# A change to a kernel

A Trainium2 kernel in raw Bass. Each change is traced through the code before it is run; then its result is given, and at the end why.

## The inputs

From the reference program:

~~~python
D_MODEL = 1024
BATCH = 1
SEQ = 512
DEPTH = 1
CHUNK = 64
EPS = 1e-6
POOL_WINDOWS = (2, 4, 8, 16)
POOL_WIDTH = D_MODEL
POOL_GROUP = POOL_WIDTH // len(POOL_WINDOWS)
LRU_WIDTH = D_MODEL
LRU_BLOCKS = 16
LRU_BLOCK = LRU_WIDTH // LRU_BLOCKS
CONV_WIDTH = 4
LRU_C = 8.0
SB_HEADS = 8
SB_HEAD_DIM = 128
SB_WIDTH = SB_HEADS * SB_HEAD_DIM
Q_BLOCK = 128
N_BRANCH = 3
IN_COLS = POOL_WIDTH + LRU_WIDTH + 3 * SB_WIDTH + N_BRANCH * D_MODEL
D_FF = ((8 * D_MODEL + 3 * 256 - 1) // (3 * 256)) * 256
DEPTH_2 = 2
ROPE_THETA = 10000.0
NORM_EPS = 1e-6
F32 = jnp.float32
SSM_HEAD_DIM = 64
SSM_HEADS = D_MODEL // SSM_HEAD_DIM
SSM_INNER = SSM_HEADS * SSM_HEAD_DIM
SSM_STATE = 128
SSM_GROUPS = 2
SSM_CONV_CH = SSM_INNER + 2 * SSM_GROUPS * SSM_STATE
DIFF_HEAD_DIM = 64
DIFF_HEADS = D_MODEL // (2 * DIFF_HEAD_DIM)
DIFF_WIDTH = DIFF_HEADS * 2 * DIFF_HEAD_DIM
EVEN_SIZES = (SSM_INNER, SSM_CONV_CH, SSM_HEADS, DIFF_WIDTH, DIFF_WIDTH, DIFF_WIDTH)
S5_WIDTH = D_MODEL // 2
def setup_inputs(seed=0):
    out = dict(first_inputs(seed))
    for name, value in second_inputs(seed + 1).items():
        if name != "x":
            out[name + "_2"] = value
    return out
def setup_inputs(seed=0):
    import zlib
    import numpy as np
    out = dict(_drawn_inputs(seed))
    spreads = {}
    factors = {'norm_mix': 2.905,
     'b_gate': 8.0,
     'b_rg': 8.0,
     'b_ig': 8.0,
     'q_norm': 8.0,
     'k_norm': 8.0,
     'norm_ffn': 3.538,
     'norm_mix_2': 6.0,
     'ev_conv_b_2': 21.839,
     'ev_d_skip_2': 200.0,
     'ev_gate_norm_2': 32.447,
     'ev_subln_2': 36.679,
     'od_lam_re_2': 64.0,
     'od_lam_im_2': 42.28,
     'od_log_step_2': 49.848,
     'od_b_re_2': 60.496,
     'od_b_im_2': 56.696,
     'od_c_re_2': 59.36,
     'od_c_im_2': 57.288,
     'od_d_skip_2': 49.288,
     'od_b_glu_2': 200.0,
     'od_q_norm_2': 47.436,
     'od_kv_norm_2': 47.797,
     'norm_ffn_2': 7.887,
     'norm_final_2': 191.746}
    for name, (base, spread) in spreads.items():
        noise = np.random.default_rng([zlib.crc32(name.encode()), seed]).standard_normal(out[name].shape)
        drawn = base * np.exp(spread * noise) if base else spread * noise
        out[name] = jnp.asarray(drawn.astype(out[name].dtype))
    for name, factor in factors.items():
        out[name] = (out[name] * factor).astype(out[name].dtype)
    return out
~~~

## The kernel

This version passes the check below. Parts that the changes do not touch are left out, as marked.

~~~python
from contextlib import ExitStack
from itertools import chain
import numpy as np
import concourse.bass as bass
from concourse import mybir
F32 = mybir.dt.float32
F32R = mybir.dt.float32r
I32 = mybir.dt.int32
ALU = mybir.AluOpType
ACT = mybir.ActivationFunctionType
AX = mybir.AxisListType
P = 128
S = 512
D = 1024
KT = D // P
# ... lines 16 to 22 left out
NS = 5
# ... lines 24 to 59 left out
    + tiles_of("od_in") + tiles_of("uq") + tiles_of("uk") + tiles_of("uv") + tiles_of("glu")
# ... lines 61 to 83 left out
def last_panel(name, t=-1):
    return PARTS[name, t % STAGE[name][0]][-1][0]
# ... lines 86 to 100 left out
TAPS = 4
CH = S // TAPS
# ... lines 103 to 127 left out
TWO_PI = 2.0 * np.pi
ONE_TURN = float(np.nextafter(np.float32(TWO_PI), np.float32(0)))
# ... lines 130 to 132 left out
MAGIC = 1.5 * 2.0**23
# ... lines 134 to 172 left out
        self.eng, self.sem, self.count = eng, sem, 0
# ... lines 174 to 178 left out
    for _ in range(n):
# ... lines 180 to 182 left out
    ends, at = [], 0
# ... lines 184 to 186 left out
    done, at = {}, 0
# ... lines 188 to 194 left out
def build(nc, xt, weights, vectors, late, consts, masks, w_gates, positions, out):
    ctx = ExitStack()
    with ctx:
        def sb(name, shape, dt=F32):
            return ctx.enter_context(nc.sbuf_tensor(name, shape, dt))
        def sem(name):
            return ctx.enter_context(nc.semaphore(name))
        X = sb("X", [P, KT, S])
# ... lines 203 to 209 left out
        T = sb("T", [P, 4, S])
        ACC = sb("ACC", [P, S])[:]
        SQ = sb("SQ", [P, S])[:]
        R = sb("R", [P, S])[:]
        small = sb("small", [P, 256])
        cols = sb("cols", [P, 24])
        RT = cols[:, 0:4]
# ... lines 217 to 226 left out
        ps = ctx.enter_context(nc.psum_tensor("ps", [P, 8, S], F32))
        def vec(name, i=0, n=1):
            at = VCOL[name][0] + i
            return V_[:, at:at + n]
        def con(name, rows=slice(0, P)):
            at, n = CCOL[name]
            return C_[rows, at:at + n]
        def mask(name):
            at, n = MCOL[name]
            return CR[:, at:at + n]
# ... lines 237 to 244 left out
        def area(at, *shape):
            n = int(np.prod(shape))
            assert at + n <= ARENA, (at, n)
            return shaped(A[:, at:at + n], shape)
        def rounded(at, n=S):
# ... lines 250 to 253 left out
        def parts_at(hi, lo, step_hi=S, step_lo=S):
# ... lines 255 to 258 left out
        VN = area(8192, 2, ST, S)
# ... lines 260 to 267 left out
        SQH = [area(XC_AT, S), area(XC_AT + S, S)]
# ... lines 269 to 285 left out
        XDT = area(XDT_AT, ST, D)
        TRI = [0, 512, 896, 1152, 1280]
        GM = area(GM_AT, 2, TRI[4])
        CS = area(CS_AT, TRI[4])
# ... lines 290 to 296 left out
        VD = [area(at + 4 * S, ST, 2 * P) for at in QV_AT]
        COS, SIN = area(27648, S), area(28160, S)
        POS, ANG, ANG2 = area(24576, S), area(25088, S), area(25600, S)
        EX = area(18432, 4, S)
# ... lines 301 to 305 left out
        OD = area(0, 10, S)
        GS = area(0, 4, S)
        UU = area(5120, 16, CH)
        DIRECT = area(7168, 16, TAPS, 32)
        BW_AT = 9216
        BW = area(BW_AT, 2, 16, P)
# ... lines 312 to 317 stand in the diff
        RQ = area(19968, S)
        LATE_ = area(22528, NL)
        QR = area(22528, 2, S)
        BB = area(24240, 2, 16, TAPS, 16)
# ... lines 322 to 328 stand in the diff
        YC = parts_at(13312, 13312 + 2048)
        YD = parts_at(5120, 7168)
        def h_tile(i):
            return H32[:, i // 8, i % 8, :]
        def four(t):
            return t.rearrange("p (q k) -> p q k", q=4)
        def by_tap(t):
# ... lines 336 to 348 stand in the diff
            at = LCOL[name][0] + i
            return LATE_[:, at:at + n]
        DTN = small[:, 64:128].rearrange("p (t h) -> p t h", t=ST)
# ... lines 352 to 359 stand in the diff
        w_hi_ready = [sem(f"w_hi_ready{i}") for i in range(NS)]
        w_ready = [sem(f"w_ready{i}") for i in range(NS)]
# ... lines 362 to 370 left out
        s_small, s_od = sem("small_ready"), sem("od_ready")
# ... lines 372 to 393 left out
        s_ang, s_sin = sem("angles_ready"), sem("sines_ready")
        s_qc, s_vd, s_rot, s_rotf, s_roped = (sem("qk_copied"), sem("v_copied"), sem("rotated"), sem("rotated_read"),
                                              sem("roped"))
        s_sc, s_mx, s_ex, s_pn, s_tr, s_pt, s_dv, s_osq, s_os, s_orms, s_or, s_osp, s_og, s_yb = (
# ... lines 398 to 400 left out
        s_s5p, s_s5a, s_s5t, s_s5w, s_bu, s_buf, s_tab, s_tabx, s_hs, s_ys, s_s5z = (
            sem("s5_params"), sem("s5_params_act"), sem("s5_turned"), sem("s5_in_weights"), sem("bu_ready"),
            sem("bu_read"), sem("table_angles"), sem("tables_ready"), sem("scans_ready"), sem("s5_out_ready"),
            sem("s5_zeroed"))
        s_s5b, s_s5c, s_tapped, s_direct, s_hre, s_him = (
# ... lines 406 to 412 stand in the diff
        block = ctx.enter_context(nc.Block())
        def r(ap):
# ... lines 415 to 437 left out
        def _(sp):
            def panel(p):
                if p >= NS:
                    sp.wait_ge(gemm_done, p - NS + 1)
                src = weights[PSTART[p]:PSTART[p] + P * PSIZE[p]].rearrange("(p c) -> p c", p=P)
                sp.dma_start(w_raw[:, p % NS, 0:PSIZE[p]], src).then_inc(w_loaded[p % NS], 16)
# ... lines 444 to 476 stand in the diff
            sp.wait_ge(s_out, 16 * KT)
        @block.gpsimd
        def _(pool):
            state = {"lo": 0}
            def lo_to(end):
                for p in range(state["lo"], min(end, PANELS)):
                    n = PSIZE[p] // 2
                    pool.wait_ge(w_hi_ready[p % NS], p // NS + 1)
                    for c in (slice(0, n), slice(n, 2 * n)):
                        sub = nc.gpsimd.tensor_tensor(w_lo[:, p % NS, c], w_raw[:, p % NS, c],
                                                      w_hi[:, p % NS, c].bitcast(F32), ALU.subtract)
                    sub.then_inc(w_ready[p % NS], 1)
                state["lo"] = max(state["lo"], end)
            lo_to(last_panel("down2") + 3)
            pool.wait_ge(gemm_done, last_panel("down2") + 1)
            for at, n in ((BW_AT, 4096), (13312, 5120)):
# ... lines 493 to 508 stand in the diff
                    pool.wait_ge(s_ys, s - 1)
                h_im = S5H[s % 2][1]
                nc.gpsimd.tensor_tensor(h_im, g_re, sn, ALU.mult)
                nc.gpsimd.tensor_tensor(S5T[1], g_im, cs, ALU.mult).then_inc(s_him, 1)
# ... lines 513 to 516 left out
        def _(pe):
            mm_ = nc.tensor.matmul
            def units(tile, x, arrive=None):
# ... lines 520 to 523 left out
                for p, k0, n in PARTS[tile]:
                    pe.wait_ge(w_ready[p % NS], p // NS + 1)
                    for k in range(k0, k0 + n):
# ... lines 527 to 532 left out
                        mm = mm_(ps[:, bank, :], r(wl), xh, start=False, stop=(k == kt - 1))
                        if k == k0 + n - 1:
                            mm.then_inc(gemm_done, 1)
                        yield
            def token_units(tile, x):
                kt = PARTS[tile][-1][1] + PARTS[tile][-1][2]
                for bank, use in USE[tile]:
                    if use:
                        pe.wait_ge(bank_free[bank], use)
                for q in range(ST):
                    o = ps[:, USE[tile][q // 2][0], 256 * (q % 2):256 * (q % 2) + 256]
                    for p, k0, n in PARTS[tile]:
                        pe.wait_ge(w_ready[p % NS], p // NS + 1)
                        for k in range(k0, k0 + n):
                            c = slice(256 * (k - k0), 256 * (k - k0) + 256)
                            wh, wl = w_hi[:, p % NS, c], w_lo[:, p % NS, c]
                            xh, xl = r(x[0](k)[:, P * q:P * q + P]), r(x[1](k)[:, P * q:P * q + P])
                            mm_(o, xh, r(wh), start=(k == 0), stop=False)
                            mm_(o, xh, r(wl), start=False, stop=False)
                            mm = mm_(o, xl, r(wh), start=False, stop=(k == kt - 1))
                            if q == ST - 1 and k == k0 + n - 1:
                                mm.then_inc(gemm_done, 1)
                            if k % 2:
                                yield
            def tile(name, t, x, arrive=None):
                for _ in units((name, t), x, arrive):
                    pass
# ... lines 560 to 562 left out
            def norm_cols(n, bank=6):
                pe.wait_ge(s_acc, NORM[n] + 1)
                for b in range(ST):
                    mm = mm_(ps[:, bank, b:b + 1], ACC[:, P * b:P * b + P], con("ones")[:, 0:1], start=True, stop=True)
                mm.then_inc(s_ncol, 1)
            def norm_spread(n, bank=7, rt=RT):
# ... lines 569 to 571 left out
                for b in range(ST):
                    mm = mm_(ps[:, bank, P * b:P * b + P], rt[:, b:b + 1].to_broadcast([P, P]), con("ident"),
                             start=True, stop=True)
                mm.then_inc(s_nspread, 1)
            def head_sums(i):
# ... lines 577 to 581 left out
                mm.then_inc(s_hnmm, 1)
            def head_spread(i):
# ... lines 584 to 590 left out
                mm.then_inc(s_hnb, 1)
# ... lines 592 to 825 left out
            def value_sums(head):
# ... lines 827 to 835 left out
                mm.then_inc(s_dv, 1)
            def square_sum(head):
# ... lines 838 to 841 left out
                mm.then_inc(s_os, 1)
            def root_spread(head):
# ... lines 844 to 847 left out
                mm.then_inc(s_osp, 1)
            def attend_diff(fill):
                scores(0)
                for c in range(32):
# ... lines 852 to 860 left out
                    for kb in range(i + 1):
                        mm = nc.tensor.transpose(ps[:, 6, P * kb:P * kb + P], EX[:, 2 * (c % 2), P * kb:P * kb + P],
                                                 con("ident"))
                    mm.then_inc(s_tr, 1)
# ... lines 865 to 890 left out
            tile("od_in", 2, HX)
            norm_spread("mix3")
            for t in (3, 4, 5):
                tile("od_in", t, HX)
            pe.wait_ge(s_s5b, 1)
            pe.wait_ge(s_s5c, 1)
            skip = LCOL["skip"][0]
            mm_(ps[:, 4, :], con("ident", slice(96, 128)), LATE_[96:128, skip:skip + S], start=True, stop=False)
            for t in range(16):
                for c in range(2):
                    mm = mm_(ps[:, 4, 32 * t:32 * t + 32], BW[:, c, t, :], C0[:, c, t, :], start=False,
                             stop=(t == 15 and c == 1))
            mm.then_inc(s_tapped, 1)
            def turn_b(b):
# ... lines 905 to 908 left out
                for q in range(4):
                    n = 4 * b + q
                    mm = nc.tensor.transpose(ps[:, 5 - b % 2, P * q:P * q + P], BW[:, n // 16, n % 16, :], con("ident"))
                mm.then_inc(s_s5t, 1)
            tile("od_in", 6, HX)
            for b in range(4):
                turn_b(b)
            tile("od_in", 7, HX)
# ... lines 917 to 919 left out
            tile("od_in", 8, HX)
            norm_spread("cq")
            tile("od_in", 9, HX)
            norm_cols("ckv")
            norm_spread("ckv")
# ... lines 925 to 931 stand in the diff
                                 UU[:, 4 * s + q, :], start=True, stop=True)
                mm.then_inc(s_bu, 1)
            def outputs_of(s):
                h_re, h_im = S5H[s % 2]
                if s:
                    pe.wait_ge(s_gelu, s)
                pe.wait_ge(s_hre, s + 1)
                pe.wait_ge(s_him, 2 * s + 2)
                for q in range(4):
# ... lines 941 to 943 left out
                    mm = mm_(ps[:, 2, at + 1:at + CH], CW[:, 1, t, :], h_im[:, at:at + CH - 1], start=False, stop=True)
                mm.then_inc(s_ys, 1)
            def rotate_mla(i):
                if i:
                    pe.wait_ge(s_rotf, 16 + i)
                    pe.wait_ge(s_qc, 16 + i)
                else:
# ... lines 951 to 956 stand in the diff
            inputs_of(0)
# ... lines 958 to 961 left out
            for t in range(3):
                tile("uq", t, QC)
            pe.wait_ge(s_s5c, 2)
# ... lines 965 to 1002 stand in the diff
                        mm = mm_(ps[64 * a:64 * a + 64, 3, P * kb:S], VM[:, kb, 64 * h:64 * h + 64],
                                 probs_mla(pair, a)[:, kb, P * kb:S], start=(kb == 0), stop=(kb == 3))
                mm.then_inc(s_dv, 1)
            def fill_mla():
                pe.wait_ge(s_yg, 4)
                for t in range(4):
                    yield from units(("glu", t), YG)
                pe.wait_ge(s_yc, 4)
                for t in range(8):
                    yield from units(("out3a", t), YC)
            for b in range(2):
# ... lines 1014 to 1019 stand in the diff
                pair, i = divmod(s, 4)
                n = MLA_FILL[s]
# ... lines 1022 to 1027 stand in the diff
                    pe.wait_ge(s_pt, 32 + s)
                for a in range(2):
                    for kb in range(i + 1):
                        mm = nc.tensor.transpose(ps[:, 6 + a, P * kb:P * kb + P], T[:, 2 * (s % 2) + a, P * kb:P * kb + P],
                                                 con("ident"))
                mm.then_inc(s_tr, 1)
# ... lines 1034 to 1044 left out
        def _(act):
# ... lines 1046 to 1048 left out
            def hi_to(end):
                for p in range(state["hi"], min(end, PANELS)):
                    act.wait_ge(w_loaded[p % NS], 16 * (p // NS + 1))
                    nc.scalar.copy(w_hi[:, p % NS, 0:PSIZE[p]], w_raw[:, p % NS, 0:PSIZE[p]]
                                   ).then_inc(w_hi_ready[p % NS], 1)
                state["hi"] = max(state["hi"], end)
            def finished(name, t):
                hi_to(last_panel(name, t) + 4)
                act.wait_ge(gemm_done, last_panel(name, t) + 1)
# ... lines 1058 to 1064 left out
            def root(n, bank=6):
                act.wait_ge(s_ncol, NORM[n] + 1)
                A_(ROOT, ps[:, bank, 0:4], ACT.Sqrt, bias=con("eps"), scale=1.0 / NORMS[NORM[n]][2]).then_inc(s_root, 1)
            def x_squares(name, n):
                for t in range(8):
                    hi_to(last_panel(name, t) + 4)
# ... lines 1071 to 1083 stand in the diff
            act.wait_ge(s_con, 16)
            def copy_qk(half, t):
                name = ("qk_a", "qk_b")[half]
                i, (bank, _) = 8 * half + t, USE[name, t][0]
# ... lines 1088 to 1091 left out
            def copy_rows(tile, dst, ready, rms=True):
                for q in range(ST):
                    bank = USE[tile][q // 2][0]
                    link(A_(dst(q), ps[:, bank, 256 * (q % 2):256 * (q % 2) + 256], ACT.Copy,
                            scale=RT[:, q:q + 1] if rms else 1.0))
                    if q % 2:
                        act.sem_inc(bank_free[bank], 1)
                act.sem_inc(ready, 1)
# ... lines 1100 to 1106 left out
            A_(HS, small[:, 96:128], ACT.Sqrt, bias=con("eps"), scale=1.0 / P).then_inc(s_hnrms, 1)
# ... lines 1108 to 1111 left out
            def log_terms(c):
# ... lines 1113 to 1118 left out
                A_(t, t, ACT.Ln, bias=1.0).then_inc(s_l, 1)
            def attend(half, beside):
# ... lines 1121 to 1124 left out
                for c in range(first, end):
# ... lines 1126 to 1133 left out
                    A_(WT[:, TRIK[j]:TRIK[j] + w], T[:, 2 + c % 2, 0:w], ACT.Exp).then_inc(s_w, 1)
            def beside_a(s):
# ... lines 1136 to 1142 left out
                if s == 12:
                    act.wait_ge(s_hnq, 2)
                    A_(HS, small[:, 96:128], ACT.Sqrt, bias=con("eps"), scale=1.0 / P).then_inc(s_hnrms, 1)
# ... lines 1146 to 1158 left out
            def gate_sigmoid(i, t):
# ... lines 1160 to 1162 left out
                A_(T[:, q, :], T[:, q, :], ACT.Sigmoid, bias=vec("b_gate", 8 * i + t)).then_inc(s_sig, 1)
                hi_to(last_panel(f"gate{i}", t) + 5)
            def lru_acts(j):
# ... lines 1166 to 1179 left out
                for t, q in pair:
                    A_(T[:, 2 + q, :], T[:, 2 + q, :], ACT.Sqrt, scale=-1.0).then_inc(s_lsq, 1)
# ... lines 1182 to 1257 left out
            for s in range(32):
# ... lines 1259 to 1262 left out
                for a in range(2):
                    act.wait_ge(s_seg, 2 * s + a + 1)
                    A_(T[:, 2 * (s % 2) + a, 0:w], ps[:, 4 + a, 0:w], ACT.Exp,
                       bias=CN[:, i, 2 * pair + a:2 * pair + a + 1]).then_inc(s_e, 1)
# ... lines 1267 to 1276 left out
            def exponentials(c):
# ... lines 1278 to 1281 left out
                for a in range(2):
                    b = 50 + 4 * (c % 2) + a
                    link(A_(EX[:, 2 * (c % 2) + a, 0:w], ps[:, 4 + a, 0:w], ACT.Exp,
                            scale=0.125, bias=small[:, b:b + 1], accum_out=small[:, b + 2:b + 3]))
                    act.sem_inc(s_ex, 1)
# ... lines 1287 to 1296 left out
            def head_root(head):
                act.wait_ge(s_os, head + 1)
                A_(cols[:, 12:16], ps[:, 7, 0:4], ACT.Sqrt, bias=con("eps"), scale=1.0 / P).then_inc(s_orms, 1)
# ... lines 1300 to 1320 left out
            def s5_scales(j):
# ... lines 1322 to 1325 left out
                if j == 4:
                    act.wait_ge(s_s5p, 1)
                    link(A_(s5[:, 1], s5[:, 1], ACT.Exp))
                    link(A_(s5[:, 3], s5[:, 2], ACT.Sin))
                    link(A_(s5[:, 4], s5[:, 2], ACT.Sin, scale=0.5))
                    act.sem_inc(s_s5a, 1)
            ffn(2, "mix3", s5_scales)
# ... lines 1333 to 1354 stand in the diff
                for c, name in enumerate(("c_re", "c_im")):
                    spread = A_(C0[rows, c, :, 16 * half:16 * half + 16], col(name)[rows], ACT.Copy, scale=(1.0, -1.0)[c])
            spread.then_inc(s_s5c, 1)
            for half in range(2):
                rows = slice(64 * half, 64 * half + 64)
                for c in range(2):
# ... lines 1361 to 1371 stand in the diff
            for t in range(4, 7):
# ... lines 1373 to 1382 stand in the diff
                hi_to(last_panel("od_in", t) + 4)
                act.wait_ge(s_od, t + 1)
# ... lines 1385 to 1391 stand in the diff
                finished(name, t)
                dst = KN[:, t, :] if name == "uk" else QR[:, t, :] if t < 2 else QN[:, t - 2, :]
                link(nc.scalar.copy(dst, ps[:, bank, :]))
                act.sem_inc(bank_free[bank], 1)
                if name == "uq" and t < 2:
                    act.sem_inc(s_qc, 1)
                hi_to(last_panel(name, t) + 5)
# ... lines 1399 to 1424 stand in the diff
                act.wait_ge(s_mx, 32 + s + 1)
                if s >= 2:
# ... lines 1427 to 1433 stand in the diff
                for name, t in DONE_MLA.get(s, []):
                    hi_to(last_panel(name, t) + 5)
                    if name == "glu":
                        bank = USE[name, t][0][0]
# ... lines 1438 to 1444 stand in the diff
            for s in range(16):
                pair, i = divmod(s, 4)
# ... lines 1447 to 1452 stand in the diff
                for a in range(2):
                    copied = nc.scalar.copy(probs_mla(pair, a)[:, 0:i + 1, P * i:P * i + P],
# ... lines 1455 to 1461 left out
        def _(dve):
# ... lines 1463 to 1468 left out
            def split(dst, k, src, s):
                hi, lo = dst[0](k), dst[1](k)
                link(v.tensor_copy(hi, src))
                link(v.tensor_tensor(lo, src, hi.bitcast(F32), ALU.subtract))
                dve.sem_inc(s, 1)
            def scaled(dst, k, src, gain, s):
                hi, lo = dst[0](k), dst[1](k)
                link(v.tensor_scalar(hi, src, gain, None, ALU.mult))
                link(v.scalar_tensor_tensor(lo, src, gain, hi.bitcast(F32), ALU.mult, ALU.subtract))
                dve.sem_inc(s, 1)
            def add_square(n, k):
                dve.wait_ge(s_sq, SQ_BASE[n] + k + 1)
                link(v.tensor_tensor(ACC, ACC, SQ, ALU.add))
                dve.sem_inc(s_sqadd, 1)
                if k == NORMS[NORM[n]][1] - 1:
                    dve.sem_inc(s_acc, 1)
# ... lines 1485 to 1521 left out
            def log1p(out_, e, t, t2):
                for _ in log1p_steps(out_, e, t, t2):
# ... lines 1524 to 1533 stand in the diff
            log1p(small[:, 16:24], small[:, 8:16], small[:, 32:40], small[:, 40:48])
            link(v.tensor_scalar(small[:, 0:8], vec("lru_lambda", 0, 8), -1.0, 0.0, ALU.mult, ALU.max))
# ... lines 1536 to 1569 left out
            def keep(c):
# ... lines 1571 to 1582 left out
                v.tensor_tensor(sp_[:, 0:P], sp_[:, 0:P], con("causal01"), ALU.mult).then_inc(s_sp, 1)
# ... lines 1584 to 1901 left out
            for c in range(32):
# ... lines 1903 to 1906 left out
                dve.wait_ge(s_ex, 2 * c + 2)
# ... lines 1908 to 2002 left out
            def od(t):
                scaled_out("od_in", t, OD[:, t, :])
                dve.sem_inc(s_od, 1)
# ... lines 2006 to 2019 stand in the diff
                link(v.tensor_copy(hi, src))
                link(v.tensor_tensor(lo, src, hi.bitcast(F32), ALU.subtract))
# ... lines 2022 to 2025 left out
            for half in range(2):
                rows = slice(64 * half, 64 * half + 64)
                for c in range(2):
                    link(v.tensor_copy(BW[rows, c].rearrange("p t (j h n) -> p t j h n", j=TAPS, h=2)[:, :, :, half, :],
                                       BB[rows, c]))
            dve.sem_inc(s_s5b, 1)
            od_taps(2)
# ... lines 2033 to 2040 stand in the diff
            dve.wait_ge(s_tapped, 1)
            def tapped(rows):
                return ps[rows, 4, :].rearrange("p (t c) -> p t c", t=16)
            link(v.tensor_copy(DIRECT[:, :, 3, :], tapped(slice(0, P))))
            for i in range(3):
                for j in range(i + 1):
                    lag = 3 - i + j
                    link(v.tensor_copy(DIRECT[32 * j:32 * j + 32, :, i, :], tapped(slice(32 * lag, 32 * lag + 32))))
            dve.sem_inc(s_direct, 1)
            od(6)
# ... lines 2051 to 2056 stand in the diff
            copy_rms("cq", RQ)
            add_square("ckv", 1)
# ... lines 2059 to 2065 left out
            def rope_mla(i):
# ... lines 2067 to 2070 left out
                dve.sem_inc(s_rotf, 1)
# ... lines 2072 to 2074 left out
            def recurrence(s):
# ... lines 2076 to 2097 left out
                link(v.tensor_tensor(h_re, g_re, cs_, ALU.mult))
                link(v.tensor_tensor(tmp, g_im, sn_, ALU.mult))
# ... lines 2100 to 2115 stand in the diff
                split_gelu(m)
            def mla_maxima(s):
# ... lines 2118 to 2124 stand in the diff
                split(YD, pair, ps[:, 3, :], s_ym)
# ... lines 2126 to 2137 stand in the diff
                link(v.tensor_tensor(X[:, t, :], X[:, t, :], ps[:, bank, :], ALU.add))
                dve.sem_inc(bank_free[bank], 1)
# ... lines 2140 to 2149 left out
            for s in range(16):
# ... lines 2151 to 2153 left out
                dve.wait_ge(s_ex, 64 + 2 * s + 2)
# ... lines 2155 to 2173 left out
def pack(inputs):
# ... lines 2175 to 2178 left out
    def padded(w, heads, width, at, to=P):
# ... lines 2180 to 2183 left out
    uq = f["od_w_uq_2"][0].reshape(384, 8, 96)
    uq_nope, uq_rope = uq[:, :, :64].reshape(384, 512), uq[:, :, 64:].reshape(384, 256)
    ukv = f["od_w_ukv_2"][0].reshape(256, 8, 128)
    uk = np.ascontiguousarray(ukv[:, :, :64]).reshape(256, 512)
    uv = np.ascontiguousarray(ukv[:, :, 64:]).reshape(256, 512)
# ... lines 2189 to 2223 left out
        for at in (0, 32, 64):
# ... lines 2225 to 2239 left out
        "b_glu": tiles(f["od_b_glu_2"]), "od_q_norm": tiles(f["od_q_norm_2"]),
# ... lines 2241 to 2246 left out
    for row in range(32):
# ... lines 2248 to 2253 left out
        "time": np.tile(np.arange(0, S, TAPS, dtype=np.float32), (P, 1)), "skip": skip.reshape(P, 512),
# ... lines 2255 to 2280 left out
~~~

## The check

Each version is built for the chip and then run in the instruction-level simulator with its race detector on. The run must end, and the outputs must be finite and agree with the reference within bounds. A version can fail by a data race, a semaphore race, a deadlock, NaN or inf, wrong values, a read of memory that it has not written, or a refusal by the build. The simulator fills memory that was never written with NaN and refuses most reads of bytes that still belong to an earlier tile.

## Change 1, to the kernel above

~~~diff
--- before.py
+++ after.py
@@ -312,6 +312,8 @@
         CW = area(13312, 2, 16, P)
         C0 = area(17408, 2, 16, 32)
         SG = [area(17408, S), area(17920, S)]
+        POWERS = area(28336, 21, 16)
+        HALF_B = POWERS[:, 16, 0:4]
         KN = area(18432, 4, S)
         COSM, SINM = area(20480, S), area(20992, S)
         POSM, ANGM, ANGM2 = area(21504, S), area(22016, S), area(19968, S)
@@ -322,7 +324,6 @@
         CC = area(26288, 2, 16, TAPS, 16)
         QN = area(24240, 4, S)
         VM = area(26288, ST, S)
-        POWERS = area(28336, 21, 16)
         QC = (lambda k: rounded(18432 + S * k)), (lambda k: rounded(S * (4 + k)))
         KC = (lambda k: rounded(21504 + S * k)), (lambda k: rounded(S * (7 + k)))
         YG = parts_at(BW_AT, BW_AT + 2048)
@@ -336,13 +337,15 @@
             return t.rearrange("p (i k) -> p k i", i=TAPS)
         def in_time(t):
             return t.rearrange("p (k i) -> p k i", i=TAPS)
-        TURN, WHOLE = T[:, 2, :], T[:, 3, :]
-        SINES = [[T[:, 0, :], T[:, 1, :]]] + [[h_tile(2 * i), h_tile(2 * i + 1)] for i in range(3)]
+        TURNS = [area(26288 + S * s, S) for s in range(4)]
+        WHOLES = [area(24240 + S * s, S) for s in range(4)]
+        SINES = [[T[:, 0, :], T[:, 1, :]], [T[:, 2, :], T[:, 3, :]], [h_tile(0), h_tile(1)], [h_tile(2), h_tile(3)]]
         S5X = [h_tile(6), h_tile(7)]
         S5G = [h_tile(8), h_tile(9)]
         S5H = [[h_tile(10 + 2 * i), h_tile(11 + 2 * i)] for i in range(2)]
         S5T = [h_tile(14), h_tile(15)]
         S5_BANKS = (4, 6)
+        MLA_BANKS = (4, 5, 2)
         def probs_mla(pair, a):
             return H32[:, pair % 2, 4 * a:4 * a + 4, :]
         def lvec(name, i=0, n=1):
@@ -352,8 +355,7 @@
         CN = small[:, 128:192].rearrange("p (t h) -> p t h", t=ST)
         HS = small[:, 64:96]
         s5 = small[:, 64:256].rearrange("p (a b) -> p a b", a=12)
-        s_moved = [sem(f"quarter_moved{i}") for i in range(4)]
-        X_MOVED, U_MOVED, GELU_MOVED = 16, 16 + 256, 16 + 512
+        s_xin = [sem(f"x_loaded{i}") for i in range(4)]
         s_vec, s_con, s_msk, s_late, s_gw, s_pos = (sem("vectors_loaded"), sem("consts_loaded"), sem("masks_loaded"), sem("late_loaded"),
                                              sem("gate_w_loaded"), sem("positions_loaded"))
         w_loaded = [sem(f"w_loaded{i}") for i in range(NS)]
@@ -406,7 +408,7 @@
             sem("b_spread"), sem("c_spread"), sem("taps_ready"), sem("direct_ready"), sem("states_re_ready"),
             sem("states_im_ready"))
         s_yc = sem("y_s5_ready")
-        s_turn, s_whole, s_gelu = sem("turns_ready"), sem("whole_turns_ready"), sem("gelu_ready")
+        s_turn, s_gelu, s_regrouped, s_gs = sem("turns_ready"), sem("gelu_ready"), sem("s5_regrouped"), sem("s5_copied")
         s_yg, s_gsig, s_ym, s_mq = sem("glu_in_ready"), sem("glu_gate_ready"), sem("y_odd_ready"), sem("latents_ready")
         s_vm = sem("v_mla_ready")
         s_fin, s_out = sem("final_ready"), sem("out_stored")
@@ -444,33 +446,15 @@
             def x_part(i):
                 sp.dma_start(X[:, 2 * i:2 * i + 2, :],
                              xt[2 * P * i:2 * P * i + 2 * P, :].rearrange("(k p) s -> p k s", p=P)
-                             ).then_inc(s_moved[i], 16)
+                             ).then_inc(s_xin[i], 16)
+            panel(0)
             x_part(0)
-            panel(0)
             panel(1)
             x_part(1)
             x_part(2)
             x_part(3)
-            def u_by_tap(m):
-                sp.wait_ge(s_od, m + 1)
-                for q in range(4):
-                    for j in range(TAPS):
-                        sp.dma_start(UU[32 * j:32 * j + 32, 4 * m + q, :], OD[32 * q:32 * q + 32, m, CH * j:CH * j + CH]
-                                     ).then_inc(s_moved[m], 16)
-            def gelu_by_channel(m):
-                sp.wait_ge(s_gelu, m + 1)
-                for q in range(4):
-                    for i in range(TAPS):
-                        sp.dma_start(GS[32 * q:32 * q + 32, m, CH * i:CH * i + CH], UU[32 * i:32 * i + 32, 4 * m + q, :]
-                                     ).then_inc(s_moved[m], 16)
-            gelu_after = (("uq", 2), ("uq", 5), ("uk", 3), ("uv", 1))
             for p in range(2, PANELS):
                 panel(p)
-                for m in range(4):
-                    if p == last_panel("od_in", m) + NS:
-                        u_by_tap(m)
-                    if p == last_panel(*gelu_after[m]) + NS:
-                        gelu_by_channel(m)
             for k in range(KT):
                 sp.wait_ge(s_fin, k + 1)
                 sp.dma_start(out[P * k:P * k + P, :], area(S * k, S)).then_inc(s_out, 16)
@@ -493,16 +477,9 @@
                 nc.gpsimd.memset(A[:, at:at + n], 0.0).then_inc(s_s5z, 1)
                 lo_to(state["lo"] + 1)
             nc.gpsimd.memset(A[:, 7168:7168 + 2048], 0.0).then_inc(s_s5z, 1)
-            lo_to(last_panel("od_in", 4))
-            def fractions(s):
-                pool.wait_ge(s_whole, s + 1)
-                nc.gpsimd.tensor_tensor(TURN, TURN, WHOLE, ALU.subtract).then_inc(s_tab, 1)
-            fractions(0)
             lo_to(last_panel("od_in") + 3)
             for s in range(4):
                 (sn, cs), (g_re, g_im) = SINES[s], S5G
-                if s < 3:
-                    fractions(s + 1)
                 lo_to(last_panel(("uq", "uq", "uk", "uv")[s], (1, 4, 2, 1)[s]) + 3)
                 pool.wait_ge(s_hs, s + 1)
                 if s >= 2:
@@ -925,7 +902,7 @@
             def inputs_of(s):
                 if s >= 2:
                     pe.wait_ge(s_buf, s - 1)
-                pe.wait_ge(s_moved[s], U_MOVED)
+                pe.wait_ge(s_od, s + 1)
                 for c in range(2):
                     for q in range(4):
                         mm = mm_(ps[:, S5_BANKS[s % 2] + c, CH * q:CH * q + CH], BW[:, c, 4 * s + q, :],
@@ -951,6 +928,19 @@
                     pe.wait_ge(s_od, 10)
                 mm_(ps[:, 3, :], con("rot32"), QR[:, i - 1, :] if i else OD[:, 9, :], start=True, stop=True
                     ).then_inc(s_rot, 1)
+            def regroup(m):
+                pe.wait_ge(s_gelu, m + 1)
+                if m:
+                    pe.wait_ge(s_yg, m)
+                    pe.wait_ge(s_gs, m)
+                else:
+                    pe.wait_ge(s_rotf, 16 + 3)
+                for i in range(TAPS):
+                    for q in range(4):
+                        rows = slice(32 * i, 32 * i + 32)
+                        mm = mm_(ps[32 * q:32 * q + 32, 3, CH * i:CH * i + CH], con("ident", rows)[:, rows],
+                                 UU[rows, 4 * m + q, :], start=True, stop=True)
+                mm.then_inc(s_regrouped, 1)
             for b in range(4):
                 pe.wait_ge(bank_free[b], uses_through(b, "od_in"))
             pe.wait_ge(s_s5w, 8)
@@ -965,38 +955,49 @@
             outputs_of(0)
             inputs_of(2)
             rotate_mla(1)
-            for t in range(3, 6):
-                tile("uq", t, QC)
+            tile("uq", 3, QC)
+            tile("uq", 4, QC)
             rotate_mla(2)
+            tile("uq", 5, QC)
             outputs_of(1)
             inputs_of(3)
             pe.wait_ge(s_mq, 5)
-            for t in range(4):
-                tile("uk", t, KC)
+            tile("uk", 0, KC)
+            tile("uk", 1, KC)
+            regroup(0)
+            tile("uk", 2, KC)
+            tile("uk", 3, KC)
             outputs_of(2)
-            for i in range(2):
-                for _ in token_units(("uv", i), KC):
-                    pass
+            for _ in token_units(("uv", 0), KC):
+                pass
+            regroup(1)
+            for _ in token_units(("uv", 1), KC):
+                pass
             outputs_of(3)
+            regroup(2)
             def mla_scores(s):
                 pair, i = divmod(s, 4)
                 w = P * i + P
+                banks = [MLA_BANKS[(2 * s + a) % 3] for a in range(2)]
                 if s:
-                    pe.wait_ge(s_ex, 64 + 2 * s)
+                    pe.wait_ge(s_ex, 64 + 2 * s - 1)
                 for a in range(2):
                     rows = slice(64 * a, 64 * a + 64)
-                    mm_(ps[:, 4 + a, 0:w], QN[rows, pair, P * i:P * i + P], KN[rows, pair, 0:w], start=True, stop=False)
+                    mm_(ps[:, banks[a], 0:w], QN[rows, pair, P * i:P * i + P], KN[rows, pair, 0:w], start=True, stop=False)
                 for a in range(2):
                     h = 2 * pair + a
                     rows = slice(32 * (h % 4), 32 * (h % 4) + 32)
-                    mm_(ps[:, 4 + a, 0:w], QR[rows, h // 4, P * i:P * i + P], OD[rows, 9, 0:w], start=False, stop=False)
+                    mm_(ps[:, banks[a], 0:w], QR[rows, h // 4, P * i:P * i + P], OD[rows, 9, 0:w], start=False, stop=False)
                 for a in range(2):
-                    mm_(ps[:, 4 + a, P * i:w], mask("ident"), mask("neg_chunk"), start=False, stop=True
+                    mm_(ps[:, banks[a], P * i:w], mask("ident"), mask("neg_chunk"), start=False, stop=True
                         ).then_inc(s_sc, 1)
             def mla_values(pair):
                 pe.wait_ge(s_pt, 32 + 4 * pair + 4)
                 if pair:
                     pe.wait_ge(s_og, 8 + pair)
+                else:
+                    pe.wait_ge(s_yg, 4)
+                    pe.wait_ge(s_gs, 4)
                 for kb in range(4):
                     for a in range(2):
                         h = 2 * pair + a
@@ -1014,6 +1015,7 @@
                 pe.wait_ge(bank_free[b], uses_through(b, "uv"))
             pe.wait_ge(s_vm, 2)
             pe.wait_ge(s_roped, 16 + 3)
+            pe.wait_ge(s_gelu, 4)
             fill = fill_mla()
             mla_scores(0)
             for s in range(16):
@@ -1022,6 +1024,8 @@
                 run(fill, n // 2)
                 if s + 1 < 16:
                     mla_scores(s + 1)
+                if s == 0:
+                    regroup(3)
                 run(fill, n - n // 2)
                 pe.wait_ge(s_pn, 32 + s + 1)
                 if s:
@@ -1071,13 +1075,14 @@
                     act.wait_ge(s_x, X_BASE[name] + t + 1)
                     square(n, t, X[:, t, :])
             act.dma_start(V_[:], vectors).then_inc(s_vec, 16)
+            hi_to(2)
             act.dma_start(C_[:], consts).then_inc(s_con, 16)
             act.dma_start(MASKS32, masks).then_inc(s_msk, 16)
-            hi_to(2)
             for k in range(KT):
-                act.wait_ge(s_moved[k // 2], X_MOVED)
+                act.wait_ge(s_xin[k // 2], 16)
                 square("mix", k, X[:, k, :])
-            hi_to(4)
+                if k == 1:
+                    hi_to(NS)
             act.wait_ge(s_vec, 16)
             link(A_(small[:, 0:8], vec("lru_lambda", 0, 8), ACT.Abs))
             A_(small[:, 8:16], small[:, 0:8], ACT.Exp, scale=-1.0).then_inc(s_small, 1)
@@ -1333,22 +1338,16 @@
             act.dma_start(POSM.bitcast(I32), positions.to_broadcast([P, S])).then_inc(s_pos, 16)
             hi_to(last_panel("od_in", 1) + 4)
             root("mix3")
-            def turns(s):
-                for q in range(4):
-                    turn = A_(TURN[:, CH * q:CH * q + CH], lvec("time", 0, CH), ACT.Copy,
-                              scale=s5[:, 2, 4 * s + q:4 * s + q + 1])
-                turn.then_inc(s_turn, 1)
             def sines(s):
                 sn, cs = SINES[s]
                 act.wait_ge(s_tab, s + 1)
-                A_(sn, TURN, ACT.Sin, scale=ONE_TURN)
-                link(A_(cs, TURN, ACT.Sin, scale=ONE_TURN / 2))
+                A_(sn, TURNS[s], ACT.Sin, scale=ONE_TURN)
+                link(A_(cs, TURNS[s], ACT.Sin, scale=ONE_TURN / 2))
                 link(A_(cs, cs, ACT.Square))
                 A_(cs, cs, ACT.Identity, scale=-2.0, bias=con("ones")[:, 0:1]).then_inc(s_tabx, 1)
             def col(name):
                 return lvec(name, 0, 256).rearrange("p (t c) -> p t c", t=16)
             act.wait_ge(s_s5p, 2)
-            turns(0)
             act.wait_ge(s_s5z, 2)
             for half in range(2):
                 rows = slice(64 * half, 64 * half + 64)
@@ -1361,11 +1360,12 @@
                     spread = nc.scalar.copy(CW[rows, c].rearrange("p t (i h n) -> p t i h n", i=TAPS, h=2)[:, :, :, half, :],
                                             CC[rows, c])
             spread.then_inc(s_s5c, 1)
+            act.wait_ge(s_s5c, 2)
+            for t in range(16):
+                turn = A_(TURNS[t // 4][:, CH * (t % 4):CH * (t % 4) + CH], lvec("time", 0, CH), ACT.Copy,
+                          scale=s5[:, 2, t:t + 1])
+            turn.then_inc(s_turn, 1)
             hi_to(last_panel("od_in", 4) + 4)
-            act.wait_ge(s_ang, 2)
-            link(A_(SINM, ANGM, ACT.Sin))
-            A_(COSM, ANGM, ACT.Sin, scale=0.5).then_inc(s_sin, 1)
-            sines(0)
             def copy_b(b):
                 act.wait_ge(s_s5t, b + 1)
                 nc.scalar.copy(A[:, BW_AT + 512 * b:BW_AT + 512 * b + 512], ps[:, 5 - b % 2, :]).then_inc(s_s5w, 1)
@@ -1373,10 +1373,16 @@
                 hi_to(last_panel("od_in", t) + 4)
                 act.wait_ge(s_od, t + 1)
                 square("cq", t - 4, OD[:, t, :])
+            hi_to(last_panel("od_in", 6) + 5)
+            act.wait_ge(s_ang, 2)
+            link(A_(SINM, ANGM, ACT.Sin))
+            A_(COSM, ANGM, ACT.Sin, scale=0.5).then_inc(s_sin, 1)
+            sines(0)
             for b in range(4):
                 copy_b(b)
             hi_to(last_panel("od_in", 7) + 4)
             root("cq")
+            sines(1)
             for b in range(4, 8):
                 copy_b(b)
             for t in range(7, 9):
@@ -1385,7 +1391,6 @@
                 square("ckv", t - 7, OD[:, t, :])
             hi_to(last_panel("od_in", 9) + 4)
             root("ckv")
-            turns(1)
             hi_to(last_panel("od_in") + 5)
             def latent(name, t):
                 bank = USE[name, t][0][0]
@@ -1399,26 +1404,34 @@
             def gelu(s):
                 act.wait_ge(s_ys, s + 1)
                 A_(UU[:, 4 * s:4 * s + 4, :], four(ps[:, 2, :]), ACT.Gelu_apprx_tanh).then_inc(s_gelu, 1)
+            def halve(m):
+                act.wait_ge(s_regrouped, m + 1)
+                A_(in_time(GS[:, m, :]), by_tap(ps[:, 3, :]), ACT.Copy, scale=0.5).then_inc(s_gs, 1)
+            def values(i):
+                finished("uv", i)
+                copy_rows(("uv", i), lambda q: VM[:, q, 256 * i:256 * i + 256], s_vm, False)
             act.wait_ge(gemm_done, last_panel("od_in") + 1)
-            sines(1)
-            turns(2)
+            sines(2)
             latent("uq", 0)
+            sines(3)
             latent("uq", 1)
-            sines(2)
-            turns(3)
             latent("uq", 2)
-            sines(3)
             gelu(0)
             for t in range(3, 6):
                 latent("uq", t)
             gelu(1)
-            for t in range(4):
-                latent("uk", t)
+            latent("uk", 0)
+            latent("uk", 1)
+            halve(0)
+            latent("uk", 2)
+            latent("uk", 3)
             gelu(2)
-            for i in range(2):
-                finished("uv", i)
-                copy_rows(("uv", i), lambda q: VM[:, q, 256 * i:256 * i + 256], s_vm, False)
+            values(0)
+            halve(1)
+            values(1)
             gelu(3)
+            halve(2)
+            nc.scalar.preload_act_table_set("exp_and_others")
             hi_to(last_panel("uv") + 5)
             def mla_exponentials(s):
                 w = P * (s % 4) + P
@@ -1427,7 +1440,7 @@
                     act.wait_ge(s_tr, 32 + s - 1)
                 for a in range(2):
                     b = 50 + 4 * (s % 2) + a
-                    link(A_(T[:, 2 * (s % 2) + a, 0:w], ps[:, 4 + a, 0:w], ACT.Exp, scale=96.0 ** -0.5,
+                    link(A_(T[:, 2 * (s % 2) + a, 0:w], ps[:, MLA_BANKS[(2 * s + a) % 3], 0:w], ACT.Exp, scale=96.0 ** -0.5,
                             bias=small[:, b:b + 1], accum_out=small[:, b + 2:b + 3]))
                     act.sem_inc(s_ex, 1)
             def beside_mla(s):
@@ -1438,7 +1451,7 @@
                         finished(name, t)
                         if t >= 2:
                             act.wait_ge(s_yc, t - 1)
-                        link(A_(SG[t % 2], ps[:, bank, :], ACT.Sigmoid, bias=vec("b_glu", t)))
+                        link(A_(SG[t % 2], ps[:, bank, :], ACT.Tanh, scale=0.5, bias=HALF_B[:, t:t + 1]))
                         act.sem_inc(bank_free[bank], 1)
                         act.sem_inc(s_gsig, 1)
             mla_exponentials(0)
@@ -1447,6 +1460,8 @@
                 beside_mla(s - 1)
                 if s + 1 < 16:
                     mla_exponentials(s + 1)
+                if s == 0:
+                    halve(3)
                 act.wait_ge(s_tr, 32 + s + 1)
                 if pair >= 2 and i == 0:
                     act.wait_ge(s_dv, 8 + pair - 1)
@@ -1524,10 +1539,10 @@
                     pass
             dve.wait_ge(s_vec, 16)
             for k in range(KT):
-                dve.wait_ge(s_moved[k // 2], X_MOVED)
+                dve.wait_ge(s_xin[k // 2], 16)
                 scaled(HX, k, X[:, k, :], vec("norm_mix", k), s_h)
-                if k:
-                    add_square("mix", k)
+            for k in range(1, KT):
+                add_square("mix", k)
             link(v.memset(UP[:, :, 0:PAD], 0.0))
             link(v.memset(U[:, :, 0:PAD], 0.0))
             dve.wait_ge(s_small, 1)
@@ -2006,14 +2021,18 @@
             def od_taps(t):
                 done("od_in", t)
                 bank = bank_of("od_in", t)
-                link(v.tensor_tensor(OD[:, t, :].rearrange("p (j k) -> p j k", j=TAPS),
-                                     ps[:, bank, :].rearrange("p (k j) -> p j k", j=TAPS),
-                                     R.rearrange("p (k j) -> p j k", j=TAPS), ALU.mult))
+                for q in range(4):
+                    rows = slice(32 * q, 32 * q + 32)
+                    for j in range(TAPS):
+                        move = v.tensor_tensor(UU[32 * j:32 * j + 32, 4 * t + q, :],
+                                               ps[rows, bank, :].rearrange("p (k j) -> p j k", j=TAPS)[:, j, :],
+                                               R[rows, :].rearrange("p (k j) -> p j k", j=TAPS)[:, j, :], ALU.mult)
+                link(move)
                 dve.sem_inc(bank_free[bank], 1)
                 dve.sem_inc(s_od, 1)
-            def whole(s):
-                dve.wait_ge(s_turn, s + 1)
-                v.tensor_scalar(WHOLE, TURN, MAGIC, MAGIC, ALU.add, ALU.subtract).then_inc(s_whole, 1)
+            def fractions(s):
+                link(v.tensor_scalar(WHOLES[s], TURNS[s], MAGIC, MAGIC, ALU.add, ALU.subtract))
+                v.tensor_tensor(TURNS[s], TURNS[s], WHOLES[s], ALU.subtract).then_inc(s_tab, 1)
             def latents(dst, k, src, gain, root):
                 hi, lo = dst[0](k), dst[1](k)
                 link(v.scalar_tensor_tensor(src, src, gain, root, ALU.mult, ALU.mult))
@@ -2033,8 +2052,10 @@
             angles(POSM, con("freq32"), ANGM, ANGM2, 32)
             dve.sem_inc(s_ang, 1)
             od_taps(3)
-            whole(0)
+            dve.wait_ge(s_turn, 1)
+            fractions(0)
             od(4)
+            fractions(1)
             od(5)
             add_square("cq", 1)
             dve.wait_ge(s_s5z, 3)
@@ -2051,6 +2072,9 @@
             add_square("cq", 2)
             dve.wait_ge(s_sin, 2)
             cosine(COSM)
+            fractions(2)
+            fractions(3)
+            link(v.tensor_scalar(HALF_B, vec("b_glu", 0, 4), 0.5, None, ALU.mult))
             od(7)
             rms("cq")
             od(8)
@@ -2100,16 +2124,13 @@
                 link(v.tensor_tensor(h_re, h_re, tmp, ALU.subtract))
                 dve.sem_inc(s_hre, 1)
             def split_gelu(m):
-                dve.wait_ge(s_moved[m], GELU_MOVED)
+                dve.wait_ge(s_regrouped, m + 1)
                 hi, lo = YG[0](m), YG[1](m)
-                link(v.tensor_copy(in_time(hi), by_tap(GS[:, m, :])))
-                link(v.tensor_tensor(in_time(lo), by_tap(GS[:, m, :]), in_time(hi.bitcast(F32)), ALU.subtract))
+                link(v.tensor_copy(in_time(hi), by_tap(ps[:, 3, :])))
+                link(v.tensor_tensor(in_time(lo), by_tap(ps[:, 3, :]), in_time(hi.bitcast(F32)), ALU.subtract))
                 dve.sem_inc(s_yg, 1)
-            whole(1)
             for s in range(4):
                 recurrence(s)
-                if s < 2:
-                    whole(s + 2)
                 if s < 3:
                     rope_mla(s)
             for m in range(3):
@@ -2118,7 +2139,8 @@
                 b = 50 + 4 * (s % 2)
                 for a in range(2):
                     dve.wait_ge(s_sc, 64 + 2 * s + a + 1)
-                    link(v.tensor_reduce(small[:, b + a:b + a + 1], ps[:, 4 + a, 0:P * (s % 4) + P], AX.X, ALU.max))
+                    link(v.tensor_reduce(small[:, b + a:b + a + 1], ps[:, MLA_BANKS[(2 * s + a) % 3], 0:P * (s % 4) + P],
+                                         AX.X, ALU.max))
                 v.tensor_scalar(small[:, b:b + 2], small[:, b:b + 2], -96.0 ** -0.5, None, ALU.mult).then_inc(s_mx, 1)
             def mla_tile(pair):
                 dve.wait_ge(s_dv, 8 + pair + 1)
@@ -2126,12 +2148,9 @@
                 dve.sem_inc(s_og, 1)
             def glu_out(t):
                 dve.wait_ge(s_gsig, t + 1)
-                gs = by_tap(GS[:, t, :])
-                link(v.tensor_tensor(gs, gs, in_time(SG[t % 2]), ALU.mult))
-                hi, lo = YC[0](t), YC[1](t)
-                link(v.tensor_copy(in_time(hi), gs))
-                link(v.tensor_tensor(in_time(lo), gs, in_time(hi.bitcast(F32)), ALU.subtract))
-                dve.sem_inc(s_yc, 1)
+                dve.wait_ge(s_gs, t + 1)
+                link(v.scalar_tensor_tensor(GS[:, t, :], SG[t % 2], 1.0, GS[:, t, :], ALU.add, ALU.mult))
+                split(YC, t, GS[:, t, :], s_yc)
             def add_s5(t):
                 done("out3a", t)
                 bank = bank_of("out3a", t)
~~~

### Trace

1. Hunks in order.
- Addresses: `POWERS` stays at 28336; `HALF_B` is its row 16; `TURNS` is 26288..28336, `WHOLES` 24240..26288; `SINES` uses T[0..3] and h_tile 0..3; `MLA_BANKS = (4, 5, 2)`.
- Semaphores: `s_moved` becomes `s_xin`; `s_whole` goes; `s_regrouped` and `s_gs` are new.
- SP: the tap and channel DMAs go; panel 0 precedes x.
- Pool: `fractions` goes.
- PE: `inputs_of` waits on `s_od`; `regroup` (bank 3) is new; scores use three banks; tiles are reordered.
- ACT: early copies move; the turns are built in one run; `sines` moves; `halve` and a table preload are new; tanh replaces sigmoid.
- DVE: squares come later; `od_taps` writes UU; `fractions`, HALF_B, `split_gelu` from bank 3 and `glu_out` change.

2. Start. Panels 0..4 have no slot wait, so `hi_to(NS)` at k == 1 needs only loads that SP issues unconditionally. DVE now runs all eight `scaled` calls before `add_square`. Could ACT stall them? They wait only on `s_xin` and `s_vec`, so no cycle forms.

3. TURNS and WHOLES. BB is 24240..26288 and CC 26288..28336, 2048 columns each. TURNS writes follow `act.wait_ge(s_s5c, 2)`, which closes ACT's CC reads into CW. WHOLES is written by `fractions(0)`, later on DVE than the linked BB to BW copies. TURNS ends exactly at 28336, where POWERS begins. QN (24240) is first written in `latent("uq", 2)`, after `sines(3)` has waited `s_tab >= 4`, so WHOLES is finished. VM is written after the sines on ACT, where the last read of each TURNS tile is linked, which covers the earlier one. The overlays close.

4. Does `dve.wait_ge(s_turn, 1)` deadlock? ACT reaches the turns needing `s_s5p >= 2`, set earlier on DVE, and `s_s5z >= 2`. Pool's memsets wait on down2 and its intervening `lo_to` on `w_hi_ready`, for which the printed `hi_to(last_panel("od_in", 1) + 4)` comes first. None needs `fractions(0)`. `s_tab` rises 1..4 and `sines` waits 1..4.

5. SINES. T[2], T[3] were TURN and WHOLE and now hold table 1. h_tile(0) is first written in `sines(2)`, behind `gemm_done` for the last od_in panel. MLA exponentials overwrite T only after ACT's `gelu(3)`, whose `s_ys` comes after PE's waits on `s_him` and `s_hre`; the table reads are finished.

6. `od_taps`. For q=0,j=0: UU[0:32,4t] takes bank rows 0:32, column order (k j), j=0, times R rows 0:32. For q=3,j=3: UU[96:128,4t+3]. One input is PSUM and one SBUF, both starting in quadrant q, so the two-SBUF-input hazard does not arise. All 16 moves are disjoint and precede `link(move)` and `s_od`; VectorE is strict FIFO. `inputs_of(s)` waits `s_od >= s+1`: the right tile.

7. `regroup(m)` mapping. UU row 32i+c, tile 4m+q, column k goes to bank 3 row 32q+c, column 128i+k. `by_tap` reads (i k) as k,i and `in_time` stores (k i): correct. Operands are 32 by 32 blocks on one row group with outputs on a quadrant, so matched. Could `start=True` spoil earlier columns? It clears bits over bank and quadrant, not data, and nothing accumulates there; values stay. Consecutive i use different row tiles into one bank, a pair the Trainium skill's PSUM page warns about; the four q's separate equal quadrants by three matmuls, and no printed semaphore does.

8. Bank 3 handover. `regroup(0)` waits `s_rotf >= 19`, the third rope. For m=1 it waits `s_yg >= 1` and `s_gs >= 1`, so both readers of m=0 are finished. m=2 waits 2 and 2, m=3 waits 3 and 3; `mla_values(0)` waits 4 and 4. PE never overwrites early.

9. Cycle test. `regroup(0)` needs recurrences 0..2; these need `inputs_of(2)`, already issued, and Pool's s=1 products, whose panels ACT splits in the uq latents. `regroup(1)` needs `split_gelu(0)`, after recurrence 3; that needs `inputs_of(3)`, `outputs_of(1)` and Pool's s=2, all earlier on PE or fed by latent uk 0. `regroup(3)` comes after `mla_scores(1)`. `fill_mla` starts with `pe.wait_ge(s_yg, 4)`; the first `MLA_FILL` values are left out, as is the call of `split_gelu(3)`, so a cycle at s=0 cannot be shown.

10. Who reads bank 3 after `regroup(m)`? ACT: `act.wait_ge(s_regrouped, m + 1)` then `by_tap(ps[:, 3, :])` into GS. DVE: `dve.wait_ge(s_regrouped, m + 1)` then two reads of `by_tap(ps[:, 3, :])`. Is either reader held for the other? `halve` raises `s_gs`, which in DVE only `glu_out` waits on; `split_gelu` raises `s_yg`, which `halve` does not wait on. The waits in `regroup` concern the next round. For m=1, PE issues `regroup(1)` only after `s_yg >= 1`, so DVE has then reached `split_gelu(1)`; ACT comes to `halve(1)` from `values(0)`. The same event `s_regrouped = 2` releases both, on all 128 partitions of one bank. For m=2, both again stand behind `s_regrouped = 3`, ACT after `gelu(3)`.
The Trainium skill, on its PSUM page, says that ScalarE and VectorE on the same bank and quadrant collide, read against read included, and that readers get wrong data. Previously both reads were of GS in SBUF, filled by DMA, so this pair is new.

11. MLA scores. Tile n = 2s+a uses bank n mod 3 of (4, 5, 2). At s=1: n=2 on bank 2, n=3 on bank 4; the wait 64+1 covers n=0's exponential. At s=15: n=30, 31 need n=27 and 28; the wait 64+29 covers n through 28. Bank 2 is released by `pe.wait_ge(s_gelu, 4)`. Whether the fill tiles use bank 2 is left out; the `range(2)` wait covers banks 0 and 1. The small columns alternate by s%2 and the s-2 readers are finished. Closed as far as printed.

12. GLU arithmetic. 0.5·gelu·(tanh(0.5x+0.5b)+1) equals gelu·sigmoid(x+b). HALF_B is linked on DVE before `s_yg`, which leads to the glu matmuls and then to ACT's tanh. `glu_out` waits on `s_gs` and on `s_gsig`; YC is split in time order. The ScalarE page places tanh in `exp_and_others`. Whether the builder accepts the preload name is not shown.

13. Weighing. Layout, counts, overlays and arithmetic close. The open fault is step 10: two engines on PSUM bank 3, released by the same count, with no edge between them, a bank conflict first possible at m=0 and most exposed at m=1 and m=2. The row tiles of step 7 are a weaker second. The doubt is whether a read against a read is reported by the check. The forecast is a bank conflict between `halve` and `split_gelu`, held with moderate confidence.

Verdict before the run: it fails with a data race (chance of passing: 46 in 100).

### Result

The version failed with a data race.

~~~text
PsumBankConflict: PSUM bank conflict (core 0): PE WRITE(ps) and the earlier PE WRITE(ps) both use PSUM bank 3, partitions 0-31, and nothing orders them: the earlier instruction is PE instruction #8743 and engine PE is only synchronized with PE instructions through #8710. PSUM collision: two Tensor Engine matmuls from different row tiles (stationary operands at SBUF partitions 0 and 32, tiling mode 32x32) write the same PSUM bank quadrant (partitions 0-31 and 0-31) without ordering. The PE array runs different row tiles of one tiling mode concurrently; on trn2 this is NRT error 1004 (PSUM_COLLISION) at 4 or more fp32 columns per matmul and silently wrong sums at 1-2 columns.
Prior Instruction I-12359 :  PE Matmult wait:S[rotated_read]>=19 out=[dt.float32@ps_set+1536:[[4096, 32], [1, 128]]] in=[dt.float32@A_set+5120:[[28672, 32], [1, 128]], dt.float32@C__set:[[835, 32], [1, 32]]] start_tensor_calc=True stop_tensor_calc=True tile_size=(32, 32) tile_position=(0, 0) 
Current Instruction I-12363 :  PE Matmult out=[dt.float32@ps_set+1664:[[4096, 32], [1, 128]]] in=[dt.float32@A_set+922624:[[28672, 32], [1, 128]], dt.float32@C__set+26752:[[835, 32], [1, 32]]] start_tensor_calc=True stop_tensor_calc=True tile_size=(32, 32) tile_position=(32, 0) 
~~~

## Trying a fix

Step 7 found this: `rotated_read>=19` marks `regroup(0)`, whose i=0 and i=1 matmuls at q=0 are tiles (0, 0) and (32, 0) in bank 3, partitions 0-31. One K=128 row tile serves every tap. Step 10's unordered readers need mending too: `split_gelu` follows `halve`, and `halve(3)` moves ahead.

~~~diff
--- before.py
+++ after.py
@@ -939,6 +939,6 @@
                     for q in range(4):
                         rows = slice(32 * i, 32 * i + 32)
-                        mm = mm_(ps[32 * q:32 * q + 32, 3, CH * i:CH * i + CH], con("ident", rows)[:, rows],
-                                 UU[rows, 4 * m + q, :], start=True, stop=True)
+                        mm = mm_(ps[32 * q:32 * q + 32, 3, CH * i:CH * i + CH], con("ident")[:, rows],
+                                 UU[:, 4 * m + q, :], start=True, stop=True)
                 mm.then_inc(s_regrouped, 1)
             for b in range(4):
@@ -1459,8 +1459,8 @@
                 pair, i = divmod(s, 4)
                 beside_mla(s - 1)
+                if s == 0:
+                    halve(3)
                 if s + 1 < 16:
                     mla_exponentials(s + 1)
-                if s == 0:
-                    halve(3)
                 act.wait_ge(s_tr, 32 + s + 1)
                 if pair >= 2 and i == 0:
@@ -2125,5 +2125,5 @@
                 dve.sem_inc(s_hre, 1)
             def split_gelu(m):
-                dve.wait_ge(s_regrouped, m + 1)
+                dve.wait_ge(s_gs, m + 1)
                 hi, lo = YG[0](m), YG[1](m)
                 link(v.tensor_copy(in_time(hi), by_tap(ps[:, 3, :])))
~~~

The identity columns select the same 32 rows, the other products being zero times finite GELU values, so results stay and only column tiles differ. `s_gs` orders the two readers of bank 3. `halve(3)` now precedes `mla_exponentials(1)`; it needs only `mla_scores(1)`, hence `s_ex >= 65` from the first exponentials, so `split_gelu(3)` can wait for it wherever its left-out call stands. A hidden overlay, bank use or the preload name could still fail; passing is likelier. Chance of passing: 72 in 100.

The patched version passed the check.

The pass confirms that the patch cures the row-tile fault; it was not run on a chip. The order between the two readers and the move of `halve(3)` were not tested alone. The patch gives up any overlap of those readers, and `mla_exponentials(1)` now follows `halve(3)`. "it needs only `mla_scores(1)`" is false: `regroup(3)` also waits for `s_gelu`, `s_yg` and `s_gs`. "wherever" is too wide: ahead of `mla_maxima(0)`, `split_gelu(3)` would deadlock.

## Why change 1 failed

The deciding rule stands in the message and on the Trainium skill's PSUM page: matmuls from different row tiles of one tiling mode must not write one bank and quadrant unordered, and issue order on PE is not enough. Before the change no matmul regrouped these rows; SP's DMAs in `gelu_by_channel` moved them within SBUF. A chip would be harmed: the page reports measured error 1004 from 4 fp32 columns per matmul, and here there are 128.

The trace in hindsight. The verdict of a data race was right, but its leading cause was not the one reported. Step 7 found the real pair and the three matmuls between; step 13 demoted it: "The row tiles of step 7 are a weaker second". It is met first, in `regroup(0)`, before either reader is released. Step 7 is loose in "Operands are 32 by 32 blocks": only the identity block is 32 by 32, and the `UU` operand is 32 by 128.

Step 10 is false in "Previously both reads were of GS in SBUF": ACT had no such read, since `halve` did not exist; in the printed lines only DVE read `GS`, in `split_gelu` and `glu_out`.

Step 10's `halve` and `split_gelu` pair fits the PSUM page's read-against-read rule, but no run reported it: the first check stopped earlier, and the patched version orders the pair with `dve.wait_ge(s_gs, m + 1)`.

The pass leaves steps 3 to 6, 11 and 12 unrefuted. Steps 9 and 11 leaned on left-out lines.

To carry over. When a change splits the contraction rows of matmuls over row tiles of one tiling mode and sends their outputs to one PSUM bank and quadrant, check that different row tiles are ordered by more than PE's queue, even where their columns are disjoint.
